# A change to a kernel

A Trainium2 kernel in raw Bass. Each change is traced through the code before it is run; then its result is given, and at the end why.

## The inputs

From the reference program:

~~~python
D_MODEL = 1024
BATCH = 1
SEQ = 256
DEPTH = 1
CTX_LEN = 256
GRID_W = 64
EPS = 1e-6
ATT_HEADS = 8
ATT_KV_HEADS = 2
ATT_GROUP = ATT_HEADS // ATT_KV_HEADS
HEAD_DIM = 128
ROPE_PAIRS_PER_AXIS = HEAD_DIM // 4
ROPE_THETA = 10000.0
Q_BLOCK = 128
GLA_HEADS = 4
GLA_DK = 64
GLA_DV = 128
GLA_RANK = 16
GLA_TAU = 16.0
GLA_CHUNK = 64
HY_WIDTH = 512
HY_ORDER = 2
HY_BANDS = 16
HY_EMB = 1 + 2 * HY_BANDS
HY_FFN = 64
HY_DECAY_SLOW = -math.log(1e-2) / 1.5
HY_DECAY_FAST = -math.log(1e-2) / 0.3
N_EXPERTS = 16
N_GROUPS = 4
EXPERTS_PER_GROUP = N_EXPERTS // N_GROUPS
TOP_K = 2
D_EXPERT = 512
N_BRANCH = 3
ATT_Q_W = ATT_HEADS * HEAD_DIM
ATT_KV_W = ATT_KV_HEADS * HEAD_DIM
GLA_K_W = GLA_HEADS * GLA_DK
GLA_V_W = GLA_HEADS * GLA_DV
KV_SPLITS = (ATT_KV_W, ATT_KV_W, GLA_K_W, GLA_V_W, 2 * GLA_RANK)
REST_SPLITS = (ATT_Q_W, GLA_K_W, GLA_V_W, 3 * HY_WIDTH, N_BRANCH * D_MODEL)
N_KV_COLS = sum(KV_SPLITS)
N_IN = N_KV_COLS + sum(REST_SPLITS)
DEPTH_2 = 2
PLE_DIM = 256
def setup_inputs(seed=0):
    out = dict(first_inputs(seed))
    for name, value in second_inputs(seed + 1).items():
        if name != "x":
            out[name + "_2"] = value
    return out
def setup_inputs(seed=0):
    import zlib
    import numpy as np
    out = dict(_drawn_inputs(seed))
    spreads = {}
    factors = {'q_norm_g': 8.0,
     'k_norm_g': 8.0,
     'gla_ba': 8.0,
     'gla_norm_g': 5.134,
     'hy_conv_b': 4.454,
     'hy_pos_b1': 8.0,
     'hy_sin_freq': 8.0,
     'hy_pos_b2': 5.719,
     'hy_decay': 2.85,
     'ab_q_norm_2': 8.0,
     'ab_kv_norm_2': 8.0,
     'c_subln_2': 8.0,
     'ffn_conv_b_2': 8.0}
    for name, (base, spread) in spreads.items():
        noise = np.random.default_rng([zlib.crc32(name.encode()), seed]).standard_normal(out[name].shape)
        drawn = base * np.exp(spread * noise) if base else spread * noise
        out[name] = jnp.asarray(drawn.astype(out[name].dtype))
    for name, factor in factors.items():
        out[name] = (out[name] * factor).astype(out[name].dtype)
    return out
~~~

## The kernel

This version passes the check below. Parts that the changes do not touch are left out, as marked.

~~~python
from collections import namedtuple
from contextlib import ExitStack
import math
import numpy as np
import concourse.bass as bass
from concourse import mybir
F32 = mybir.dt.float32
I32 = mybir.dt.int32
F32R = mybir.dt.float32r
ALU = mybir.AluOpType
ACT = mybir.ActivationFunctionType
AX = mybir.AxisListType
# ... lines 13 to 20 left out
RAW = 5
RAW_FIRST = 3
WS = 3
AHEAD = 2
# ... lines 25 to 32 left out
Q = (4, 5, 6, 7)
S = (2, 3)
# ... lines 35 to 44 left out
def shape_constants():
# ... lines 46 to 64 left out
    out |= {"Rax": rax, "Ra": ra, "Rb": rb}
# ... lines 66 to 81 left out
    small = ["ident", "ones", "freq", "negt", "row0", "rank", "fold", "eps", "Tf", "Tb", "SGf", "SGb", "SFf", "SFb",
             "Rax", "Ra", "Rb", "cosx", "sinx"]
    at, n = {}, 0
    for k in small:
        at[k] = (n, out[k].shape[1])
# ... lines 87 to 120 left out
for _s, _names in {"sums": ("ps", "tr", "rw", "gr"), "filter_pe": ("ang", "f", "hsm", "hf"),
                   "gla_pe": ("la", "cum", "ke", "kk", "ss", "gs", "go"), "gate_pe": ("rt", "gt", "gb", "tt", "cnt", "gx", "sg", "ptp", "scat", "crw", "rsb"),
                   "down": ("dn", "fd0", "fd1"), "filter_dve": ("anga", "angc", "F", "PM", "hsum", "HF"),
                   "gla_dve": ("GA1", "LAm", "LA", "KE", "KI", "SS", "AT", "YGLA"), "norm_dve": ("ABs", "sqs", "z", "var", "xn", "x1", "wor", "dnr", "pgm", "XRv", "RSS", "RWs", "CRW", "rrd", "xs2"),
                   "gate_dve": ("scr", "GH", "cntv", "idx", "P", "G4", "gates", "GD", "SGT", "GT", "XGl"),
                   "norm_act": ("ssq", "std", "mo", "G", "pga", "XRa", "RSB"), "gate_act": ("S3", "XGh", "PTs", "GB", "fg"), "expert_pe": ("hs", "ht", "ds", "ys"),
                   "filter_act": ("dec", "AB", "hid", "HFa"),
                   "gla_act": ("GKT", "GA", "GV", "LAe", "LAl", "GKK", "GQ", "EN", "KEe", "OG")}.items():
    SHARED.update({_n: _s for _n in _names})
class Book:
    def __init__(self, sem):
# ... lines 132 to 138 stand in the diff
        if not self.final and label not in self.value:
            return self.of(label[0]), 0, 0
        return self.of(label[0]), self.value[label], self.level[label]
    def bank(self, *label):
        return self.banks.get(label, 0)
    def load(self, name, n=1):
        return self.sem("ld_" + name), 16 * n
    def place(self, i):
        if len(self.places) <= i or self.placed_of != len(self.stream):
            wide = next((j for j, p in enumerate(self.stream) if p.place is not None), len(self.stream))
            order = list(range(RAW_FIRST, RAW)) + [(wide + j) % RAW_FIRST for j in range(RAW_FIRST)]
            self.places, count, last = [], [0] * RAW, [None] * RAW
            for j in range(max(i + 1, len(self.stream))):
                s = j % RAW_FIRST if j < wide else order[(j - wide) % RAW]
                count[s] += 1
                self.places.append((s, count[s], last[s]))
                last[s] = j
            self.placed_of = len(self.stream)
        return self.places[i]
# ... lines 158 to 163 stand in the diff
        return self.cuts().index(i) % WS if i < len(self.stream) else 0
    def before(self, i):
        n = self.cuts().index(i)
        return self.cuts()[n - WS] if n >= WS else None
class Program:
    def __init__(self, book, eng):
        self.book, self.eng, self.seen = book, eng, {}
        self.pieces, self.ahead = lambda: 0, lambda level: None
    def up(self, *label, by=1):
        b, s = self.book, SHARED.get(label[0], label[0])
        b.count[s] = b.count.get(s, 0) + by
        b.value[label], b.level[label] = b.count[s], self.pieces()
        return b.of(label[0]), by
    def wait_ge(self, sem, value, level=0):
        self.ahead(level)
        if value > self.seen.get(id(sem), 0):
            self.seen[id(sem)] = value
            self.eng.wait_ge(sem, value)
# ... lines 182 to 186 left out
class Memory:
# ... lines 188 to 203 left out
        at = nc.sbuf_base
        self.arena = sb("arena", ARENA)
        self.pairs = nc.alloc_sbuf_tensor_at("pairs", [128, ARENA], F32R, offset=at)
        self.bank = [ctx.enter_context(nc.psum_tensor(f"bank{i}", [128, 512], F32)) for i in range(8)]
        self.stat_at = {}
        self.lay_out()
    def f(self, o, n, split=None):
        assert o + n <= ARENA
        ap = self.arena[:, o:o + n]
        return ap if split is None else ap.rearrange("p (a b) -> p a b", a=split)
# ... lines 214 to 220 left out
    def cols(self, name, n):
        if name not in self.stat_at:
            o = sum(k for _, k in self.stat_at.values())
# ... lines 224 to 227 left out
    def C(self, name):
        o, n = CAT[name]
        return self.cst[:, o:o + n]
    def vcol(self, name, i=0, n=1):
        return self.vec[:, VOFF[name] + i:VOFF[name] + i + n]
    def lay_out(self):
# ... lines 234 to 311 left out
        self.P = self.pairs[:, 20424:21192].rearrange("p (i n) -> p i n", i=2)
# ... lines 313 to 319 left out
        self.AM, self.RRl = f(ARENA - 1280, 512), f(ARENA - 768, 512)
# ... lines 321 to 324 left out
        self.CSK = f(6144, 512, 2)
# ... lines 326 to 329 left out
        self.QT, self.KT, self.VV = f(b, 2048, 8), f(b + 2048, 2048, 8), f(b + 4096, 2048, 2)
        t1 = [f(512 * i, 512) for i in range(4)]
        e = [f(b + 6144 + 512 * i, 512) for i in range(8)]
        self.PT = [e[4], e[5]]
# ... lines 334 to 336 left out
        self.CQ, self.CSQ, self.CK = f(0, 768, 3), f(768, 768, 3), f(1536, 512, 2)
        self.CR, self.CRR = e[3][:, 0:256], e[3][:, 256:512]
        parts = lambda o, k: self.pairs[:, o:o + 256 * k].rearrange("p (k t) -> p k t", k=k)
        self.CQS = Op(parts(b + 3072, 3), parts(b + 1024, 3), None)
        self.CKS = Op(parts(b + 4608, 2), parts(b + 5632, 2), None)
        self.RNl = self.RNb + e[0:2]
        self.A0 = f(b, 1024, 2)
        self.HFF = pair(b + 1024, 11, "HFF")
        self.XC2 = pair(b + 6144, 8, "XC2")
        self.Ec = [e[0], e[1], t1[0]]
        self.E2c = [e[2], e[3], t1[1]]
        self.RNc = [f(b + 10240, 512), t1[2]]
        self.RCc = [f(6656, 512), t1[3]]
        self.RQc, self.RRc = f(b + 9216, 512), f(b + 9728, 512)
def named(op, name, per=2):
    return Op(op.hi, op.lo, lambda k: ("lo", name, k // per))
def tokens_of(X, i):
    return Op(X.hi[:, :, i * 128:i * 128 + 128], X.lo[:, :, i * 128:i * 128 + 128], X.ready)
def tensor_program(K, M, pe):
    P = Program(K, pe)
    at, up, C, D, bank = K.at, P.up, M.C, M.D, M.bank
    turn, held, taken, late, ahead = {}, {}, [0], [], [AHEAD]
    P.pieces = lambda: taken[0] + ahead[0]
    def mm(o, l, r, start, stop):
        return pe.matmul(o, l, r, start=start, stop=stop, skip_group_check=True)
    def mm3(o, l, r, start, stop):
        mm(o, l[0], r[0], start, False)
        mm(o, l[0], r[1], False, False)
        return mm(o, l[1], r[0], False, stop)
    def chain(o, sides):
        for i, (l, r) in enumerate(sides):
            last = mm(o, l, r, i == 0, i == len(sides) - 1)
# ... lines 369 to 371 left out
    def claim(label, free, among=Q):
        turn[among] = turn.get(among, 0) + 1
        b = among[turn[among] % len(among)]
        if b in held:
            P.wait_ge(*at(*held[b]))
        held[b], K.banks[label] = free, b
        return bank[b]
    def take(src, k0, nk, c0, n, raw=False, place=None):
        i = taken[0]
        taken[0] += 1
# ... lines 382 to 391 left out
        K.used[h.n] = label or ("used", h.n)
        inst.then_inc(*up(*K.used[h.n]))
    def group(name, m0, src, c0, nt, Xs, nk, free, width=128, banks=Q, hook=None, each=None):
        units = [(j, X) for j in range(nt) for X in Xs]
        n = nt * width
        per = min(PIECE // n, nk)
        outs = []
        for k0 in range(0, nk, per):
            kk = min(per, nk - k0)
            h = take(src, k0, kk, c0, n)
            for i in range((len(units) + 1) // 2):
                m = m0 + 2 * i // len(Xs)
                if k0 == 0:
                    outs.append(claim(("pj", name, m), free(m), banks))
                for u, (j, X) in enumerate(units[2 * i:2 * i + 2]):
                    c = slice(j * width, j * width + width)
                    for k in range(kk):
                        P.wait_ge(*at(*X.ready(k0 + k)))
                        last = mm3(outs[i][0:width, u * 256:u * 256 + 256], (h.hi[:, k, c], h.lo[:, k, c]),
                                   (X.hi[:, k0 + k, :], X.lo[:, k0 + k, :]), k0 + k == 0 and u == 0, k0 + k == nk - 1)
                if k0 + kk == nk and 2 * i + 2 < len(units):
                    last.then_inc(*up("pj", name, m))
                if each and 2 * i + 2 < len(units):
                    each()
            if k0 + kk == nk:
                leave(h, last, "pj", name, m)
            else:
                leave(h, last)
            if hook:
                hook()
            if each:
                each()
    def project(name, src, c0, tiles, Xs, nk, free, width=128, banks=Q, hook=None):
        per = 4 // len(Xs) if width == 128 else tiles
        for t0 in range(0, tiles, per):
            group(name, t0, src, c0 + t0 * width, min(per, tiles - t0), Xs, nk, free, width, banks, hook)
    def token_major(name, src, c0, n, blocks, nk, free, banks=Q, hook=None):
        per = 512 // n
        kp = min(PIECE // n, nk)
        outs = [claim(("pj", name, i), free(i), banks) for i in range(0, len(blocks), per)]
        for k0 in range(0, nk, kp):
            h = take(src, k0, kp, c0, n)
            for i, X in enumerate(blocks):
                for k in range(kp):
                    P.wait_ge(*at(*X.ready(k0 + k)))
                    last = mm3(outs[i // per][:, (i % per) * n:(i % per) * n + n],
                               (X.hi[:, k0 + k, :], X.lo[:, k0 + k, :]), (h.hi[:, k, :], h.lo[:, k, :]),
                               k0 + k == 0 and i % per == 0, k0 + k == nk - 1)
                if k0 + kp == nk and i % per == per - 1 and i + 1 < len(blocks):
                    last.then_inc(*up("pj", name, i + 1 - per))
                if hook and i + 1 < len(blocks):
                    hook()
            if k0 + kp == nk:
                leave(h, last, "pj", name, len(blocks) - per)
            else:
                leave(h, last)
            if hook:
                hook()
    def mod_columns():
        while late:
            c = late.pop(0)
# ... lines 453 to 456 left out
            for m in range(4):
                o = 512 * (c % 2) + 128 * m
                last = mm(bank[0][:, 2 * (4 * c + m):2 * (4 * c + m) + 2], M.mrow[0:4, o:o + 128], C("fold")[0:4, :],
                          True, True)
            last.then_inc(*up("modcol", c))
    def mod_chunk(c):
        for k0 in (0, 4):
# ... lines 464 to 467 left out
            for k in range(4):
                for i, x in enumerate((h.hi, h.lo)):
                    last = mm(o[:, :], M.sct[:, 4 * (k0 + k):4 * (k0 + k) + 128], x[:, k, :],
# ... lines 471 to 479 left out
    def mod_whole(c, k0, n, b):
        for k in range(k0, k0 + n):
# ... lines 482 to 486 left out
            last = mm(bank[b][:, :], M.sct[:, 4 * k:4 * k + 128].bitcast(F32), whole[0].hi[:, k % 4, :], k == 0, k == 7)
# ... lines 488 to 491 left out
    def turn_block(key, src, among=Q, parts=1, name=None):
        outs = [claim(("tr", key, j), ("lo", name, j) if name else ("mo", key, j), among) for j in range(4)]
# ... lines 494 to 502 left out
    def rows(key, w, X, nk, r0, tile, ready, first, last_, free, among, order, place=None, label=None, hook=None):
        def tiles(h, k0, i, q):
            if first and k0 == 0:
                claim(("rw", key, i, q), free(i, q), (among[2 * i + q],))
            for k in range(2):
# ... lines 508 to 510 left out
                last = mm3(bank[among[2 * i + q]][:, :], (X.hi[:, x, t], X.lo[:, x, t]), (h.hi[:, k, c], h.lo[:, k, c]),
                           first and k0 + k == 0, last_ and k0 + k == nk - 1)
            return last
        tail = max(0, nk - 4) if last_ else nk
        for k0 in range(0, tail, 2):
            h = take(w, r0 + k0, 2, 0, 1024, place=place)
            for i, q in order:
                last = tiles(h, k0, i, q)
            leave(h, last, *(label if k0 + 2 == nk else ()))
        if last_:
            pieces = [(take(w, r0 + k0, 2, 0, 1024, place=place), k0) for k0 in range(tail, nk, 2)]
            ahead[0] = 1
            for i, q in order:
                if hook and (i, q) == order[3]:
                    hook()
                for h, k0 in pieces:
                    last = tiles(h, k0, i, q)
                    if (i, q) == order[3] and k0 + 2 < nk:
                        leave(h, last)
                if (i, q) == order[3]:
# ... lines 531 to 533 left out
            ahead[0] = AHEAD
    def spread_row(c, among):
        o = claim(("gr", c), ("G", c), among)
# ... lines 537 to 539 left out
        mm(o[:, :], C("fold")[0:5, 0:1].broadcast_to([5, 128]), M.mrow[0:5, x:x + 512], True, True).then_inc(*up("gr", c))
    def norm_sums(key, rq, m, among=S):
        o = claim(("nss", key), ("nn", key), among)
        P.wait_ge(*at("nsq", key))
        for i in range(m):
            last = mm(o[:, i:i + 1], rq[:, 128 * i:128 * i + 128], C("ones")[:, 0:1], True, True)
        last.then_inc(*up("nss", key))
    def norm_spread(key, rr, n):
        P.wait_ge(*at("nro", key))
        P.wait_ge(*at("nrr", key))
        mm(bank[K.bank("nss", key)][:, 0:n], C("ones"), rr, True, True).then_inc(*up("nbc", key))
    def rotate(key, ready, R, src, parts, among=S):
        o = claim(("rot", key), ("rs", key), among)
        P.wait_ge(*at(*ready))
        n = src.shape[1]
        mm(o[0:parts, 0:n], R, src, True, True).then_inc(*up("rot", key))
    ahead[0] = 0
# ... lines 557 to 559 left out
    mm(o[0:64, 0:256], M.w1[0:33, :], M.pemb[0:33, :], True, True).then_inc(*up("ang", 0))
# ... lines 561 to 563 left out
    mm(o[0:64, 0:256], M.w2[0:64, :], M.hid[0:64, :], True, True).then_inc(*up("ang", 1))
    mod_whole(0, 0, 4, 1)
    for o_ in range(2):
        for i in range(2):
# ... lines 568 to 570 left out
            for q in (2 * o_, 2 * o_ + 1):
# ... lines 572 to 574 left out
                mm(o[:, :], M.hid[0:64, i * 128:i * 128 + 128], M.w3[0:64, q * 512:q * 512 + 512], True,
# ... lines 576 to 595 left out
    ahead[0] = AHEAD
# ... lines 597 to 599 left out
    W = D["w_in"]
    HL, HR = M.HL, M.HR
    def input_columns(c, *hooks):
        hooks = list(hooks)
        group(("u", c), 0, W, 3104 + 512 * c, 4, (HL,), 8, lambda m: ("uv", 4 * c + m + 1),
              hook=lambda: hooks.pop(0)())
# ... lines 606 to 625 left out
    def queries(m0, *hooks):
        hooks = list(hooks)
        group("aq", m0, W, 1312 + m0 * 128, 4, (HL,), 8, lambda m: ("rn", "aq", m), hook=lambda: hooks.pop(0)())
    def query_sums(m0, among):
        keys = [("aq", m0 + 2 * i) for i in range(2)]
        o = claim(("nss", keys[0]), ("nn", keys[1]), among)
        K.banks[("nss", keys[1])] = K.banks[("nss", keys[0])]
        for i, key in enumerate(keys):
            P.wait_ge(*at("nsq", key))
            for j in range(4):
                last = mm(o[:, 4 * i + j:4 * i + j + 1], M.RQq[i][:, 128 * j:128 * j + 128], C("ones")[:, 0:1], True, True)
            last.then_inc(*up("nss", key))
    def query_spread(m):
        before = ("aq", m - 2)
# ... lines 640 to 644 left out
    def query_turn(m, among):
        rotate(("aq", m), ("nn", ("aq", m)), C("Rax"), M.QR[:, m:m + 2, :].rearrange("p a t -> p (a t)"), 128, among)
# ... lines 647 to 664 left out
    project("ak", W, 0, 2, (HL, HR), 8, lambda m: ("rn", "ak", m))
# ... lines 666 to 668 left out
    steps = [lambda: [norm_sums(("ak", h), M.RQa[h], 4, (4 + h,)) for h in range(2)], lambda: query_turn(2, (2,)),
             lambda: [norm_spread(("ak", h), M.RRa[h], 512) for h in range(2)],
             lambda: [rotate(("ak", h), ("nn", ("ak", h)), C("Rax"), M.RNa[h][:, 0:256], 128) for h in range(2)]]
    token_major("av", W, 256, 256, tokens, 8, lambda i: ("VVa", i), (6, 7), lambda: steps.pop(0)())
    query_sums(4, (1,))
    def scores(u):
        h, i = u // 2, u % 2
        o = claim(("s", "a", u), ("ex", "a", u), (4 + u % 2,))
        P.wait_ge(*at("roped", ("ak", h // 4)))
# ... lines 678 to 685 stand in the diff
        last.then_inc(*up("pt", name, u))
    def weighed(u):
        h = u // 2
        o = claim(("y", "a", u), ("YA", "a", u), (2 + u % 2,))
        P.wait_ge(*at("VVa", 2))
        P.wait_ge(*at("PT", "a", u))
# ... lines 692 to 694 left out
    for i in range(16 + 3):
        if i < 16:
            scores(i)
        if 2 <= i < 16 + 2:
            flip("a", i - 2, M.Ea[(i - 2) % 3], (0, 1, 2, 3))
# ... lines 700 to 705 left out
    project("gk", W, 512, 2, (HL, HR), 8, lambda m: ("GKT", m))
    project("ga", W, 1184, 1, (HL, HR), 8, lambda m: ("GA", m))
    token_major("gv", W, 768, 512, tokens, 8, lambda i: ("GV", i))
    for i in range(4):
# ... lines 710 to 713 left out
        mm(o[:, :], M.GA[64:128, i * 128:i * 128 + 128], M.W2[64:128, :], True, True).then_inc(*up("la", i))
# ... lines 715 to 722 left out
    project("gq", W, 2336, 2, (HL,), 8, lambda m: ("GQ",))
    for d, name in enumerate(("Tf", "Tb")):
        o = claim(("cum", d), ("EN", d))
        P.wait_ge(*at("LA", 3))
        for j in range(2):
            for i in range(2):
                x, f = j * 256 + i * 128, d * 256 + j * 128
                last = mm(o[:, x:x + 128], M.LA[:, i, f:f + 128], C(name), True, True)
# ... lines 731 to 742 left out
    def states():
# ... lines 744 to 752 left out
        for n in range(3):
            for d in range(2):
# ... lines 755 to 757 left out
                for j in range(2):
                    last = mm(o[:, j * 256:j * 256 + 256], M.KE[r, c // 2, d, j * 128:j * 128 + 128],
# ... lines 760 to 762 left out
    group("og", 0, W, 2592, 4, (HL,), 8, lambda m: ("OG", m), banks=(2, 3), each=lambda: steps.pop(0)())
    def in_chunks(h):
# ... lines 765 to 768 left out
        for d in range(2):
            for i in range(2):
                x, t = (d * 2 + i) * 128, slice(i * 128, i * 128 + 128)
                last = mm(o[:, x:x + 128], M.EN[p, d, j, t], M.EP[p, d, j, t], True, True)
        last.then_inc(*up("gs", h))
    def gla_out(h):
# ... lines 775 to 777 left out
        if hh == 0:
            claim(("go", j), ("rn", "g", j), (2 + j,))
# ... lines 780 to 782 left out
        for i in range(2):
            for d in range(2):
                mm(o[:, x0 + i * 128:x0 + i * 128 + 128], M.GV[:, i, h * 128:h * 128 + 128], am[:, d, i, :],
# ... lines 786 to 788 left out
        for d in range(2):
            for c in range(4):
                last = mm(o[:, x0 + c * 64:x0 + c * 64 + 64], M.SS[p, d, j, c, :], M.EP[p, d, j, c * 64:c * 64 + 64],
# ... lines 792 to 805 left out
    def branch_gates(t0, steps):
        group("bg", t0, W, 4640 + 128 * t0, 4, (HL,), 8, lambda m: ("BG", m), banks=(6, 7) if t0 < 8 else Q,
              hook=lambda: steps.pop(0)())
    def long_branch(t0, step):
        group("hy", t0, D["w_br_hy"], 128 * t0, 4, (M.YH,), 4, lambda m: ("mt", 0, m), banks=(6, 7), hook=step)
# ... lines 811 to 816 left out
    def router_shift():
# ... lines 818 to 820 left out
        mm(o[:, 0:16], C("ones"), M.RSS, True, True).then_inc(*up("crw"))
# ... lines 822 to 841 left out
    H2S, H2T, A4, EX = M.H2S, M.H2T, (0, 1, 2, 3), ("moe_w_gate", "moe_w_up", "moe_w_down")
    def route(b, j):
# ... lines 844 to 848 left out
        for k in range(4 * j, 4 * j + 4):
            last = mm(o[:, 0:16], M.XR[:, k, b * 128:b * 128 + 128], M.RWs[:, k, :], k == 0, k == 7)
        if j:
            last.then_inc(*up("rt", b))
    def counts():
# ... lines 854 to 856 left out
        mm(o[:, 0:8], C("ones"), hot, True, True)
        mm(o[:, 8:16], C("SFb"), hot, True, True).then_inc(*up("cnt"))
# ... lines 859 to 866 left out
    def way_back():
        o = claim(("rsb",), ("RSB",), (2, 3))
        P.wait_ge(*at("rrd"))
        mm(o[:, 0:256], C("ones"), M.RRd, True, True).then_inc(*up("rsb"))
# ... lines 871 to 886 left out
    def spread():
# ... lines 888 to 893 left out
        for e0 in (0, 2):
            o = claim(("gb", e0), ("GB", e0), (0, 1))
            P.wait_ge(*at("GT"))
            for j in range(2):
                last = mm(o[:, j * 256:j * 256 + 256], C("ident")[0:4, e0 + j:e0 + j + 1].broadcast_to([4, 128]),
# ... lines 899 to 926 left out
        X = M.HDS[u % 2]
# ... lines 928 to 941 left out
    def scatter():
        for i in range(2):
            for q in range(2):
                o = claim(("rw", "dn", i, q), ("dnr", i, q), (2 * i + q,))
                P.wait_ge(*at("PTs", 1))
                for s in range(3):
                    P.wait_ge(*at("lo", "Y", (s, q)))
                    for x in (M.Y[s].hi, M.Y[s].lo):
                        last = mm(o[:, :], M.BACK[:, s, i * 128:i * 128 + 128], x[:, q, :], s == 0 and x is M.Y[s].hi, False)
# ... lines 951 to 973 left out
    def down(e):
        rows("dn", D[EX[2]][e::4], M.HD[e % 2], 4, 0, lambda k: k, lambda k: ("lo", f"HD{e}", k // 2),
                   False, e == 3, None, A4, HALVES, 3, ("dn", e))
    ahead[0] = 0
# ... lines 978 to 989 left out
    ahead[0] = AHEAD
# ... lines 991 to 1003 left out
    for e in range(1, 5):
        if e < 4:
            hidden(e)
        if e == 1:
            for c in (10, 11):
                spread_row(c, (2, 3))
# ... lines 1010 to 1018 stand in the diff
            last = mm(o[:, i * 256:i * 256 + 256], q[:, i * 128:i * 128 + 128], k, True, True)
        last.then_inc(*up(("s", "t")[b < 4], name, u))
    def weighed_half(name, u, col, among):
        o = claim(("y", name, u), ("YA", name, u), among)
        p = slice(64 * (u % 2), 64 * (u % 2) + 64)
        P.wait_ge(*at("PT", name, u))
        chain(o[p, 0:256], [(M.VV[:, j, col:col + 64], M.PT[u % 2][:, j * 256:j * 256 + 256])
# ... lines 1026 to 1029 left out
    def turn_tokens(key, name):
        ahead[0] = 1
        for b in range(2):
            for j in range(2):
                o = claim(("tr", key, b, j), ("lo", name, b, j), A4)
# ... lines 1035 to 1039 left out
        ahead[0] = AHEAD
    def ffn(i, X):
# ... lines 1042 to 1065 left out
        def down_rows(c, m0, nk):
            rows(("fd", i), wd, M.HFF, nk, m0, lambda k: (m0 + k) % 11, lambda k: ("lo", f"HFF{i}", m0 + k),
                 c == 0, c == 4, lambda b, q: ("z", ("ln", i, 1), b, q), A4, BLOCKS, None, (f"fd{i}", c))
# ... lines 1069 to 1077 left out
    def after_mixer(i, X):
# ... lines 1079 to 1083 left out
        rows(("pg", i), D["ple_w_gate"][i], X, 8, 0, lambda k: k, lambda k: ("lo", f"XSf{i}", 1, k // 4), True, True,
             lambda b, q: ("pga", i, b, q), A4, HALVES)
    mixed = [Op(M.XS.hi, M.XS.lo, lambda k: ("lo", "XSm0", k if k >= 4 else k // 2)), named(M.XS, "XSm1")]
    W = D["ab_w_in"]
    X = named(M.XS, "XS0")
    group("bq", 0, W, 0, 4, (X,), 8, lambda m: ("rn", "bq", m))
    group("bk", 0, W, 512, 4, (X,), 8, lambda m: ("rn", "bk", m),
          hook=(lambda hooks: lambda: hooks.pop(0)())([lambda: turn_group("bq", 0, C("Ra"), M.RNb), lambda: None]))
    token_major("bv", W, 1024, 512, [tokens_of(X, i) for i in range(2)], 8, lambda i: ("VV", "b", i))
    turn_group("bk", 0, C("Ra"), M.RNb)
    units = iter(range(8 + 3))
    def local_step():
        i = next(units)
        if i < 8:
# ... lines 1098 to 1100 left out
            pair_scores("b", i, M.QT[p, i // 2, :], M.KT[p, i // 2, :], 4 + i % 2, ("ms", i))
        if 2 <= i < 8 + 2:
            flip("b", i - 2, M.Eb[(i - 2) % 3], (0, 2, 1, 3))
        if i >= 3:
            P.wait_ge(*at("VV", "b", 1))
            weighed_half("b", i - 3, 64 * (i - 3), ((i - 3) % 2,))
    def latent_sums():
        o = claim(("nss", "latent"), ("nn", "latent"), (2,))
        P.wait_ge(*at("sqs"))
        for c, X2 in enumerate((M.CSQ, M.CSK)):
# ... lines 1111 to 1122 stand in the diff
    local_step()
    latent_sums()
    local_step()
    norm_spread("latent", M.RRl, 512)
    local_step()
    P.wait_ge(*at("CRz"))
    rotate(("kr", 0), ("CR",), C("Rb")[0:96, 0:96], M.CR[0:96, :], 96, (3,))
    local_step()
    ahead[0] = AHEAD
    local_step()
    def lq_turn(m0):
        for m in (m0, m0 + 2):
            rotate(("lq", m), ("rn", "lq", m), C("Rb")[0:96, 0:96], M.RNl[m // 2][0:96, :], 96, A4)
    CQS, CKS = named(M.CQS, "CQS"), named(M.CKS, "CKS")
    group("lq", 0, D["ab_w_q_up"], 0, 8, (CQS,), 3, lambda m: ("rn", "lq", m), width=96)
    h = take(D["ab_w_kv_up"], 0, 2, 0, 1024)
    for h0 in range(0, 8, 2):
        o = claim(("kn", h0), ("KTl", h0), A4)
# ... lines 1141 to 1150 left out
    for i in range(2):
        o = claim(("vl", i), ("VV", "l", i), Q)
# ... lines 1153 to 1159 left out
    for i in range(8 + 3):
        if i < 8:
# ... lines 1162 to 1164 left out
            pair_scores("l", i, M.QT[0:96, i, :], M.KT[0:96, i, :], 4 + i % 2, ("ex", "l", i))
        if 2 <= i < 8 + 2:
            flip("l", i - 2, M.Eb[(i - 2) % 3], (0, 2, 1, 3))
        if i >= 3:
            P.wait_ge(*at("VV", "l", 1))
# ... lines 1170 to 1172 left out
    W = D["c_w_qkv"]
    X = named(M.XC2, "XC2")
    order = [("cq", 0, 0), ("cq", 4, 512), ("ck", 0, 1024), ("ck", 4, 1536)]
    for n, (name, m0, c0) in enumerate(order):
        hooks = [lambda: None, lambda: None]
        if n:
            before, b0, _ = order[n - 1]
# ... lines 1180 to 1212 stand in the diff
    at, up, C, D, w = K.at, P.up, M.C, M.D, P.wait_ge
    n_cut = [0]
    def cut_until(level):
        while n_cut[0] < min(level, len(K.stream)):
            i = n_cut[0]
            n_cut[0] += 1
            p = K.stream[i]
            if not p.raw:
                n, both = p.nk * p.n, M.cut[K.slot(i)]
                w(*at("hi_w", i)[:2])
                v.tensor_tensor(both[:, PIECE:PIECE + n], M.raw[K.place(i)[0]][:, 0:n], both[:, 0:n].bitcast(F32),
                                ALU.subtract).then_inc(*up("lo_w", i))
    P.ahead, P.pieces = cut_until, lambda: n_cut[0]
# ... lines 1226 to 1240 left out
    def condition():
# ... lines 1242 to 1244 left out
        v.tensor_copy(M.sct[:, 32:156], M.sc[:, 0, 0:1].broadcast_to([128, 124])).then_inc(*up("v2"))
# ... lines 1246 to 1300 left out
    cut_until(3)
# ... lines 1302 to 1311 left out
    cut_until(5)
    filter_out(1)
    magnitudes()
    cut_until(8)
# ... lines 1316 to 1336 left out
    def input_columns(c):
        for m0 in (0, 2):
            src = M.bank[K.bank("pj", ("u", c), m0)]
            w(*at("uva", 4 * c + m0 + 1))
            for j in range(2):
                m = 4 * c + m0 + j
                conv(m, src[:, j * 256:j * 256 + 256], M.UV[:, m, :], "hy_conv_w", m, 24 + m, "uv", m)
    def products(o):
        for j in range(2):
            R, I = M.XF[:, j, :], M.XF[:, 2 + j, :]
# ... lines 1347 to 1353 left out
            v.tensor_tensor(M.YF[:, j, :], R, a, ALU.mult).then_inc(*up("v"))
# ... lines 1355 to 1357 left out
            v.tensor_tensor(M.YF[:, 2 + j, :], R, bb, ALU.mult).then_inc(*up("v"))
# ... lines 1359 to 1662 left out
    def places():
# ... lines 1664 to 1719 left out
    first = next((j for j, p in enumerate(K.stream) if p.place is not None), 0)
# ... lines 1721 to 1723 left out
    places()
# ... lines 1725 to 1733 left out
    cut_until(first + 1)
# ... lines 1735 to 1738 left out
    cut_until(first + 2)
# ... lines 1740 to 1826 left out
    cut_until(n_cut[0] + 1)
# ... lines 1828 to 1845 left out
    def turned(name, n_groups, dst, cos, sin, RN, RC, lo=0, hi=128, first=0):
        for m0 in range(first, n_groups, 4):
            for m in (m0, m0 + 2):
                x = RN[m // 2 % len(RN)]
                w(*at("rn", name, m))
                turn_cos(x[lo:hi, :] if hi < 128 else x, dst[lo:hi, m:m + 2, :] if hi < 128 else dst[:, m:m + 2, :],
                         cos[lo:hi, :], 2)
            for m in (m0, m0 + 2):
# ... lines 1854 to 1856 left out
    turned("bq", 4, M.QT, M.cosA, M.sinA, M.RNb, M.RCb)
    turned("bk", 4, M.KT, M.cosA, M.sinA, M.RNb, M.RCb)
    def masked(u):
        E = M.Eb[u % 3]
        w(*K.load("am"))
        w(*at("s", "b", u))
        if u >= 3:
            w(*at("pt", "b", u - 3))
        v.scalar_tensor_tensor(out=E, in0=M.bank[K.bank("s", "b", u)][:, :], scalar=0.125, in1=M.AM,
                               op0=ALU.mult, op1=ALU.add).then_inc(*up("ms", u))
        w(*at("ms", u))
        exponents("b", u, E, 2, 1.0)
    def counted(u):
        E = M.Eb[u % 3]
        w(*at("ex", "b", u))
# ... lines 1872 to 1889 stand in the diff
    w(*at("nbc", "latent"))
    for key, x, nk, gname, c0 in (("lq", M.CQ, 3, "ab_q_norm_2", 0), ("lk", M.CK, 2, "ab_kv_norm_2", 256)):
        for k in range(nk):
            v.scalar_tensor_tensor(out=x[:, k, :], in0=x[:, k, :], scalar=M.vcol(gname, k), in1=sums[:, c0:c0 + 256],
                                   op0=ALU.mult, op1=ALU.mult).then_inc(*(up("nn", "latent") if c0 and k == nk - 1 else
                                                                          up("pn", key, k)))
    w(*at("CR"))
    w(*at("rots", 1))
    v.tensor_tensor(M.CRR[64:96, :].unsqueeze(1), M.CR[64:96, :].unsqueeze(1), wide(M.cosB[64:96, :], 1),
# ... lines 1899 to 1903 left out
    turn_sin(("kr", 0), M.CRR[64:96, :].unsqueeze(1), M.sinB[64:96, :], M.RCb[0], 1, 64, 96)
# ... lines 1905 to 1907 left out
    turned("lq", 4, M.QT, M.cosB, M.sinB, M.RNl, M.RCb, 0, 96)
    w(*at("pj", "lq", 6))
    w(*at("roped", ("kr", 0)))
    v.tensor_copy(M.KT[64:96, :, :], wide(M.CRR[64:96, :], 8)).then_inc(*up("KTr"))
    turned("lq", 8, M.QT, M.cosB, M.sinB, M.RNl, M.RCb, 0, 96, 4)
    for i in range(8 + 1):
# ... lines 1914 to 1916 left out
        if i >= 1:
            w(*at("ex", "l", i - 1))
# ... lines 1919 to 2016 left out
    turned("cq", 8, M.QT, M.cosA, M.sinA, M.RNc, M.RCc)
    turned("ck", 8, M.KT, M.cosA, M.sinA, M.RNc, M.RCc)
    def differ(u):
        E, E2 = M.Ec[u % 3], M.E2c[u % 3]
        l, l2 = M.cols(("c", u, "l"), 2), M.cols(("e", u, "l"), 2)
        w(*at("ex", "c", u))
        w(*at("ex", "e", u))
        v.reciprocal(l2, l2).then_inc(*up("v"))
        v.reciprocal(l, l).then_inc(*up("v2"))
# ... lines 2026 to 2031 left out
        w(*at("v2"))
        w(*at("v"))
        for i in range(2):
            x = slice(i * 256, i * 256 + 256)
            v.scalar_tensor_tensor(out=E[:, x], in0=E[:, x], scalar=l[:, i:i + 1], in1=E2[:, x], op0=ALU.mult,
                                   op1=ALU.add).then_inc(*(up("en", "c", u) if i else up("v")))
    for i in range(8 + 5):
        if i < 8:
            w(*at("s", "c", i))
            exponents("c", i, M.bank[K.bank("s", "c", i)][:, :], 2, 0.125)
            w(*at("t", "c", i))
# ... lines 2043 to 2048 stand in the diff
            j = (i - 6) // 2
            x = M.MX[:, 2 * j:2 * j + 2, :]
            normed(("c", j), x.rearrange("p a t -> p (a t)"), SLN)
            cut_lo("XSm1", j, M.XS.lo[:, 2 * j:2 * j + 2, :], x, M.XS.hi[:, 2 * j:2 * j + 2, :])
    after_mixer(1)
def scalar_program(K, M, a):
    P = Program(K, a)
    at, up, C, D, w = K.at, P.up, M.C, M.D, P.wait_ge
    n_cut = [0]
    def cut_until(level):
        while n_cut[0] < min(level, len(K.stream)):
            i = n_cut[0]
            n_cut[0] += 1
            p = K.stream[i]
            if not p.raw:
                n = p.nk * p.n
                w(*K.landed(i))
                if K.before(i) is not None:
                    w(*at(*K.used.get(K.before(i), ("used", -1)))[:2])
                a.activation(M.cut[K.slot(i)][:, 0:n], M.raw[K.place(i)[0]][:, 0:n], ACT.Copy).then_inc(*up("hi_w", i))
    P.ahead, P.pieces = cut_until, lambda: n_cut[0]
# ... lines 2070 to 2104 left out
    cut_until(3)
# ... lines 2106 to 2128 left out
    cut_until(5)
    filter_out(1)
    cut_until(6)
    mod_row(1)
    cut_until(7)
    mod_row(2, 0)
    cut_until(8)
# ... lines 2136 to 2150 left out
    def input_columns(c):
        for m0 in (0, 2):
            w(*at("pj", ("u", c), m0))
            for j in range(2):
                m = 4 * c + m0 + j
                a.activation(M.UV[:, m, :], M.bank[K.bank("pj", ("u", c), m0)][:, j * 256:j * 256 + 256], ACT.Identity,
# ... lines 2157 to 2182 left out
    def norm_copy(name, m, x, rq, *free):
        key = (name, m)
        a.activation(x, M.bank[free[0]][:, 0:512], ACT.Copy).then_inc(*up("rn", name, m))
        w(*at("rn", name, m))
# ... lines 2187 to 2194 left out
    def queries(m0):
        for i in range(2):
            m = m0 + 2 * i
            w(*at("pj", "aq", m))
            norm_copy("aq", m, M.QR[:, m:m + 2, :].rearrange("p a t -> p (a t)"), M.RQq[i], K.bank("pj", "aq", m))
    def query_roots_of(m0):
        w(*at("nss", ("aq", m0 + 2)))
        for i in range(2):
            norm_root(("aq", m0 + 2 * i), query_roots[i], EPS, 4 * i)
# ... lines 2204 to 2209 left out
    for h in range(2):
        w(*at("pj", "ak", h))
        norm_copy("ak", h, M.RNa[h], M.RQa[h], K.bank("pj", "ak", h))
# ... lines 2213 to 2215 left out
    for i in (0, 2):
        w(*at("pj", "av", i))
        a.activation(M.VVa[:, i:i + 2, :], M.bank[K.bank("pj", "av", i)][:, :].rearrange("p (i n) -> p i n", i=2),
                     ACT.Copy).then_inc(*up("VVa", i))
    query_roots_of(4)
    def weights(name, u, src, E, g, scale, full=True):
# ... lines 2222 to 2224 left out
        for i in range(g):
            x = slice(i * n, i * n + n)
            label = up("ex", name, u) if i == g - 1 else up("a")
            if full:
                a.activation(E[:, x], src[:, x], ACT.Exp, bias=nm[:, i:i + 1], scale=scale,
                             accum_out=l[:, i:i + 1]).then_inc(*label)
            else:
                a.activation(E[:, x], src[:, x], ACT.Exp, bias=nm[:, i:i + 1], scale=scale).then_inc(*label)
    def flipped(name, u, PT):
        w(*at("pt", name, u))
        if u >= 2:
            w(*at("y", name, u - 2))
        a.activation(PT[u % 2], M.bank[K.bank("pt", name, u)][:, :], ACT.Copy).then_inc(*up("PT", name, u))
    for i in range(16 + 3):
        if i < 16:
            if i >= 3:
                w(*at("pt", "a", i - 3))
# ... lines 2242 to 2249 left out
    for m in range(2):
        w(*at("pj", "gk", m))
        a.activation(M.GKT[:, m, :], M.bank[K.bank("pj", "gk", m)][:, :], ACT.Copy).then_inc(*up("GKT", m))
    w(*at("pj", "ga", 0))
    a.activation(M.GA[96:128, :], M.bank[K.bank("pj", "ga", 0)][96:128, :], ACT.Copy).then_inc(*up("GA", 0))
    for i in range(4):
        w(*at("pj", "gv", i))
        a.activation(M.GV[:, i, :], M.bank[K.bank("pj", "gv", i)][:, :], ACT.Copy).then_inc(*up("GV", i))
# ... lines 2258 to 2262 left out
        a.activation(lw, lw, ACT.Exp, scale=-1.0).then_inc(*up("a"))
    w(*at("a"))
    for i in range(4):
        a.activation(M.LW[i], M.LW[i], ACT.Ln, bias=1.0).then_inc(*up("LAl", i))
# ... lines 2267 to 2271 left out
    a.activation(M.GQ, M.bank[K.bank("pj", "gq", 0)][:, :].rearrange("p (j t) -> p j t", j=2), ACT.Copy).then_inc(*up("GQ"))
# ... lines 2273 to 2292 left out
    def branch_gate(m, dst):
        w(*at("pj", "bg", m))
        a.activation(dst, M.bank[K.bank("pj", "bg", m)][:, :].rearrange("p (j t) -> p j t", j=2),
# ... lines 2296 to 2310 left out
    for j in range(4):
        if j == 2:
            w(*at("pj", "gl", 6))
# ... lines 2314 to 2342 left out
    first = next((j for j, p in enumerate(K.stream) if p.place is not None), 0)
    for k in range(8):
        if k in (3, 6):
            cut_until(first + k // 3)
# ... lines 2347 to 2435 left out
    def copied(name, m, dst, before=None, rows=128):
        w(*at("pj", name, m))
        if before:
            w(*at("roped", before))
        a.activation(dst[0:rows, :], M.bank[K.bank("pj", name, m)][0:rows, :], ACT.Copy).then_inc(*up("rn", name, m))
    def values(name, tag, dst):
        for i in range(2):
            w(*at("pj", name, i))
            a.activation(dst(i), M.bank[K.bank("pj", name, i)][:, :], ACT.Copy).then_inc(*up("VV", tag, i))
# ... lines 2445 to 2448 left out
    values("bv", "b", lambda i: M.VV[:, i, 0:512])
# ... lines 2450 to 2454 left out
    def latent(m0):
        w(*at("pj", "lc", m0))
        for j in range(min(2, 5 - m0)):
            a.activation(CQK[m0 + j], M.bank[K.bank("pj", "lc", m0)][:, j * 256:j * 256 + 256],
                         ACT.Copy).then_inc(*(up("LC", m0) if j or m0 == 4 else up("a")))
# ... lines 2460 to 2466 left out
    for i in range(8 + 3):
# ... lines 2468 to 2471 left out
        if 2 <= i < 8 + 2:
            flipped("b", i - 2, M.PT)
        if i >= 3:
            half_out("b", i - 3, (i - 3) // 2)
        if 3 <= i < 6:
            latent(2 * i - 6)
        if i == 5:
# ... lines 2479 to 2484 stand in the diff
        if i == 9:
            for name, x, nk, dst, key in (("CQS", M.CQ, 3, M.CQS, ("pn", "lq", 2)), ("CKS", M.CK, 2, M.CKS, ("nn", "latent"))):
                w(*at(*key))
                for j in range((nk + 1) // 2):
# ... lines 2489 to 2495 left out
    for h0 in range(0, 8, 2):
        w(*at("kn", h0))
        a.activation(M.KT[0:64, h0:h0 + 2, :], M.bank[K.bank("kn", h0)][0:64, :].rearrange("p (j t) -> p j t", j=2),
                     ACT.Copy).then_inc(*up("KTl", h0))
    for i in range(2):
        w(*at("vl", i))
        a.activation(M.VV[:, i, 0:512], M.bank[K.bank("vl", i)][:, :], ACT.Copy).then_inc(*up("VV", "l", i))
    for i in range(8 + 3):
        if i < 8:
            if i >= 3:
                w(*at("pt", "l", i - 3))
            weights("l", i, M.bank[K.bank("s", "l", i)], M.Eb[i % 3], 2, 96 ** -0.5)
        if 2 <= i < 8 + 2:
            flipped("l", i - 2, M.PT)
# ... lines 2510 to 2516 left out
    def layer_norm(i, which, dst):
# ... lines 2518 to 2523 left out
        def first(b, j):
# ... lines 2525 to 2528 left out
        first(0, 0)
        root(1)
        first(0, 1)
        first(1, 0)
        first(1, 1)
# ... lines 2534 to 2563 left out
                w(*at("rw", ("pg", i), b, q))
                a.activation(M.SGM[:, b, 512 * q:512 * q + 512], M.bank[K.bank("rw", ("pg", i), b, q)][:, :],
                             ACT.Sigmoid).then_inc(*up("pga", i, b, q))
    after_mixer(0)
    turned_parts("x3", "XC2", M.XC2)
# ... lines 2569 to 2582 stand in the diff
            j = (i - 4) // 2
            w(*at("y", "c", 2 * j + 1))
            norm_copy("c", j, M.MX[:, 2 * j:2 * j + 2, :].rearrange("p a t -> p (a t)"), M.RQc, 0)
        if i >= 5 and i % 2 == 1:
            norm_root(("c", (i - 5) // 2), roots[0], 1e-5)
        if i >= 5 and i % 2 == 0:
            j = (i - 6) // 2
# ... lines 2590 to 2593 left out
    P = Program(K, sp)
    at, up, D, w = K.at, P.up, M.D, P.wait_ge
# ... lines 2596 to 2603 left out
        if p.place is not None and p.place not in groups:
# ... lines 2605 to 2612 left out
        s, _, before = K.place(i)
# ... lines 2614 to 2628 left out
def gpsimd_program(K, M, g):
    P = Program(K, g)
    at, up, D, w = K.at, P.up, M.D, P.wait_ge
# ... lines 2632 to 2644 left out
    g.dma_start(M.AM, D["amask"]).then_inc(*up("ld_am", by=16))
    g.dma_start(M.LP.rearrange("p a b -> p (a b)"), D["c_lambda"].partition_broadcast(128)).then_inc(*up("ld_lp", by=16))
    for n, (i, which) in enumerate(((0, 0), (0, 1), (1, 0), (1, 1))):
# ... lines 2648 to 2662 left out
        M = Memory(nc, ctx, D, out)
        K = Book(sem)
# ... lines 2665 to 2669 left out
        K.count, K.final = {}, True
# ... lines 2671 to 2686 left out
def arrays(x):
# ... lines 2688 to 2694 left out
    blocks = lambda v: v.reshape(2, 128, 1024).transpose(1, 0, 2)
    d["xT"], d["ctxT"] = blocks(a["x"]), blocks(a["ctx"])
# ... lines 2697 to 2726 left out
~~~

## The check

Each version is built for the chip and then run in the instruction-level simulator with its race detector on. The run must end, and the outputs must be finite and agree with the reference within bounds. A version can fail by a data race, a semaphore race, a deadlock, NaN or inf, wrong values, a read of memory that it has not written, or a refusal by the build. The simulator fills memory that was never written with NaN and refuses most reads of bytes that still belong to an earlier tile.

## Change 1, to the kernel above

~~~diff
--- before.py
+++ after.py
@@ -132,7 +132,7 @@
         self.sem = sem
         self.value, self.level, self.banks, self.used = {}, {}, {}, {}
         self.stream, self.count, self.final = [], {}, False
-        self.places, self.placed_of = [], 0
+        self.places, self.placed_of, self.mark = [], 0, {}
     def of(self, family):
         return self.sem(SHARED.get(family, family))
     def at(self, *label):
@@ -158,6 +158,8 @@
     def landed(self, i):
         s, n, _ = self.place(i)
         return self.sem(f"raw{s}"), 16 * n
+    def from_mark(self, name, n):
+        return self.mark.get(name, 0) + n
     def cuts(self):
         return [i for i, p in enumerate(self.stream) if not p.raw]
     def slot(self, i):
@@ -678,8 +680,8 @@
         P.wait_ge(*at("KTa", h // 4))
         P.wait_ge(*at("roped", ("aq", h // 2 * 2)))
         mm(o[:, :], M.QTa[:, h, i * 128:i * 128 + 128], M.KTa[:, h // 4, :], True, True).then_inc(*up("s", "a", u))
-    def flip(name, u, E, order):
-        o = claim(("pt", name, u), ("PT", name, u), (6 + u % 2,))
+    def flip(name, u, E, order, b=None):
+        o = claim(("pt", name, u), ("PT", name, u), (b or 6 + u % 2,))
         P.wait_ge(*at("en", name, u))
         for j, x in enumerate(order):
             last = turned(o[:, j * 128:j * 128 + 128], E[:, x * 128:x * 128 + 128])
@@ -1010,9 +1012,9 @@
             scatter()
         down(e - 1)
     turn_block("x2", M.XT, parts=2, name="XS0")
-    def turn_group(name, m0, R, RN):
+    def turn_group(name, m0, R, RN, among=A4):
         for i in range(2):
-            rotate((name, m0 + 2 * i), ("rn", name, m0 + 2 * i), R, RN[(m0 // 2 + i) % 2], 128, A4)
+            rotate((name, m0 + 2 * i), ("rn", name, m0 + 2 * i), R, RN[(m0 // 2 + i) % 2], 128, among)
     def pair_scores(name, u, q, k, b, free):
         o = claim((("s", "t")[b < 4], name, u), free, (b,))
         for i in range(2):
@@ -1111,12 +1113,14 @@
             for i in range(2):
                 last = mm(o[:, 2 * c + i:2 * c + i + 1], X2[:, 0, 128 * i:128 * i + 128], C("ones")[:, 0:1], True, True)
         last.then_inc(*up("nss", "latent"))
-    ahead[0] = 1
+    ahead[0] = 0
+    K.mark["lc"] = taken[0]
     local_step()
     group("lc", 0, W, 1536, 4, (X,), 8, lambda m: ("LC", m), banks=(2, 3), each=local_step)
-    group("lc", 4, W, 2048, 1, (X,), 8, lambda m: ("LC", m), banks=(2,), each=local_step)
+    first = K.bank("pj", "lc", 0) or 2
+    group("lc", 4, W, 2048, 1, (X,), 8, lambda m: ("LC", m), banks=(first,), each=local_step)
     h = take(W, 0, 8, 1952, 256)
-    o = claim(("kr",), ("CR",), (3,))
+    o = claim(("kr",), ("CR",), (5 - first,))
     for k in range(8):
         last = mm3(o[0:96, 0:256], (h.hi[:, k, 160:256], h.lo[:, k, 160:256]), (X.hi[:, k, :], X.lo[:, k, :]), k == 0, k == 7)
     leave(h, last, "kr")
@@ -1180,33 +1184,41 @@
             hooks[0] = lambda before=before, b0=b0: turn_group(before, b0, C("Ra"), M.RNc)
         group(name, m0, W, c0, 4, (X,), 8, lambda m: ("rn", name, m), hook=lambda: hooks.pop(0)())
     blocks = [tokens_of(X, i) for i in range(2)]
-    token_major("cv", W, 2048, 512, blocks, 8, lambda i: ("VV", "c", i))
-    turn_group("ck", 4, C("Ra"), M.RNc)
-    token_major("cw", W, 2560, 512, blocks, 8, lambda i: ("VV", "d", i))
     def c_weighed(u):
         if u % 2 == 0:
             claim(("y2", u // 2), ("rn", "c", u // 2), (0,))
         x = 256 * (u % 2)
         P.wait_ge(*at("PT", "c", u))
-        P.wait_ge(*at("VV", "d", 1))
+        P.wait_ge(*at("VV", "c" if u < 4 else "d", 1))
         for j in range(2):
             last = mm(bank[0][:, x:x + 256], M.VV[:, j, 128 * u:128 * u + 128], M.PT[u % 2][:, j * 256:j * 256 + 256],
                       j == 0 and u % 2 == 0, j == 1)
         last.then_inc(*up("y", "c", u))
-    for i in range(8 + 5):
+    differential_units = iter(range(8 + 5))
+    def differential_step():
+        i = next(differential_units)
         if i < 8:
             P.wait_ge(*at("roped", ("cq", i // 2 * 2)))
             P.wait_ge(*at("roped", ("ck", i // 2 * 2)))
             pair_scores("c", i, M.QT[0:64, i, :], M.KT[0:64, i, :], 4 + i % 2, ("ex", "c", i))
-            pair_scores("c", i, M.QT[64:128, i, :], M.KT[64:128, i, :], 2 + i % 2, ("ex", "e", i))
+            pair_scores("c", i, M.QT[64:128, i, :], M.KT[64:128, i, :], 2, ("ex", "e", i))
         if 2 <= i < 8 + 2:
-            flip("c", i - 2, M.Ec[(i - 2) % 3], (0, 2, 1, 3))
+            flip("c", i - 2, M.Ec[(i - 2) % 3], (0, 2, 1, 3), 6)
         if 3 <= i < 8 + 3:
             c_weighed(i - 3)
         if i >= 5 and i % 2 == 1:
             norm_sums(("c", (i - 5) // 2), M.RQc, 4, (1,))
         if i >= 5 and i % 2 == 0:
             norm_spread(("c", (i - 6) // 2), M.RRc, 512)
+    K.mark["cv"] = taken[0]
+    hooks = [lambda: turn_group("ck", 4, C("Ra"), M.RNc, (4, 5)), differential_step, differential_step, differential_step]
+    ahead[0] = 0
+    token_major("cv", W, 2048, 512, blocks, 8, lambda i: ("VV", "c", i), (3, 7), lambda: hooks.pop(0)())
+    token_major("cw", W, 2560, 512, blocks, 8, lambda i: ("VV", "d", i), (3, 7), differential_step)
+    for i in range(5):
+        differential_step()
+    ahead[0] = AHEAD
+    differential_step()
     after_mixer(1, M.XS)
 def vector_program(K, M, v):
     P = Program(K, v)
@@ -1872,18 +1884,22 @@
         divided("b", u, E, 2)
     LR = M.cols("latent_roots", 4)
     v.memset(M.CR[0:64, :], 0.0).then_inc(*up("CRz"))
+    def latent_squares():
+        w(*at("sq", "lk", 0))
+        v.tensor_tensor(M.CSQ[:, 0, :], M.CSQ[:, 0, :], M.CSQ[:, 1, :], ALU.add).then_inc(*up("v"))
+        v.tensor_tensor(M.CSK[:, 0, :], M.CSK[:, 0, :], M.CSK[:, 1, :], ALU.add).then_inc(*up("v2"))
+        w(*at("v"))
+        w(*at("v2"))
+        v.tensor_tensor(M.CSQ[:, 0, :], M.CSQ[:, 0, :], M.CSQ[:, 2, :], ALU.add).then_inc(*up("sqs"))
     for i in range(8 + 1):
+        if i == 6:
+            latent_squares()
         if i < 8:
             masked(i)
         if i >= 1:
             counted(i - 1)
-        if i == 6:
-            w(*at("sq", "lk", 0))
-            v.tensor_tensor(M.CSQ[:, 0, :], M.CSQ[:, 0, :], M.CSQ[:, 1, :], ALU.add).then_inc(*up("v"))
-            v.tensor_tensor(M.CSK[:, 0, :], M.CSK[:, 0, :], M.CSK[:, 1, :], ALU.add).then_inc(*up("v2"))
-            w(*at("v"))
-            w(*at("v2"))
-            v.tensor_tensor(M.CSQ[:, 0, :], M.CSQ[:, 0, :], M.CSQ[:, 2, :], ALU.add).then_inc(*up("sqs"))
+        if i in (1, 3, 5):
+            cut_until(K.from_mark("lc", 3 + i // 2))
         if i == 7:
             norm_spread("latent", LR, M.RRl)
     sums = M.bank[2]
@@ -2043,6 +2059,8 @@
             exponents("e", i, M.bank[K.bank("t", "c", i)][:, :], 2, 0.125)
         if 1 <= i <= 8:
             differ(i - 1)
+        if i in (1, 3, 6, 8):
+            cut_until(K.from_mark("cv", {1: 3, 3: 4, 6: 5, 8: 6}[i]))
         if i >= 5 and i % 2 == 1:
             norm_spread(("c", (i - 5) // 2), roots[0], M.RRc)
         if i >= 5 and i % 2 == 0:
@@ -2479,6 +2497,8 @@
             for key, x, x2, m in (("lq", M.CQ, M.CSQ, 2), ("lk", M.CK, M.CSK, 4)):
                 w(*at("LC", m))
                 a.activation(x2, x, ACT.Square).then_inc(*up("sq", key, 0))
+        if i in (0, 2, 4, 6):
+            cut_until(K.from_mark("lc", 3 + i // 2))
         if i == 6:
             w(*at("kr"))
             a.activation(M.CR[64:96, :], M.bank[K.bank("kr")][64:96, 0:256], ACT.Copy).then_inc(*up("CR"))
@@ -2569,14 +2589,18 @@
     order = [("cq", 0), ("cq", 2), ("cq", 4), ("cq", 6), ("ck", 0), ("ck", 2), ("ck", 4), ("ck", 6)]
     for n, (name, m) in enumerate(order):
         copied(name, m, M.RNc[n % 2], order[n - 2] if n >= 2 else None)
-    values("cv", "c", lambda i: M.VV[:, i, 0:512])
-    values("cw", "d", lambda i: M.VV[:, i, 512:1024])
     for i in range(8 + 5):
         if i < 8:
             if i >= 3:
                 w(*at("pt", "c", i - 3))
             weights("c", i, M.bank[K.bank("s", "c", i)], M.Ec[i % 3], 2, 0.125)
             weights("e", i, M.bank[K.bank("t", "c", i)], M.E2c[i % 3], 2, 0.125)
+        if i in (0, 2, 5, 7):
+            cut_until(K.from_mark("cv", {0: 3, 2: 4, 5: 5, 7: 6}[i]))
+        if i == 1:
+            values("cv", "c", lambda j: M.VV[:, j, 0:512])
+        if i == 5:
+            values("cw", "d", lambda j: M.VV[:, j, 512:1024])
         if 2 <= i < 8 + 2:
             flipped("c", i - 2, M.PT)
         if i >= 4 and i % 2 == 0 and i < 8 + 3:
~~~

### Trace

1. The diff, hunk by hunk.
 - `Book` gains `mark` and `from_mark`, a piece index plus an offset.
 - `flip` takes an optional bank `b`.
 - `turn_group` takes `among`.
 - Latent section: `ahead[0]` goes from 1 to 0, mark "lc" is recorded, `first` picks bank 2 or 3 for "lc" 4, and "kr" goes to bank `5 - first`.
 - Differential section: the 13-trip loop becomes `differential_step`, hooked into "cv" and "cw" on banks (3, 7). The second scores now use only bank 2 and the flips only bank 6; `c_weighed` waits "c" or "d".
 - Vector: `latent_squares` moves to the head of trip 6; explicit cuts at "lc" and "cv".
 - Scalar: explicit cuts; `values` for "cv" and "cw" move into trips 1 and 5.

2. Piece counts. `PIECE` is not printed, but `rows` takes 2 x 1024 and `mod_whole` takes four k of 512, so 2048 fits. "lc" 0 then has two pieces (m, m+1), "lc" 4 one (m+2), "kr" one (m+3). Steps: one before, four in "lc" 0, one after "lc" 4, five after "kr": 11, matching `range(8 + 3)`.

3. Can the latent cuts deadlock? With `WS = 3`, piece m+3 needs piece m used.
 - Scalar trip 0 cuts through m+2, needing m-1 at most, which the PE finished earlier.
 - Scalar trip 2 cuts m+3. Piece m is left before local step 2, and the weights of trip 2 depend on step 2.
 - Scalar trip 4 cuts m+4, needing m+1, left before step 4. Trip 6 cuts m+5, needing "lc" 4, left before step 5.
 - Vector trips 1, 3 and 5 cut what scalar cut in trips 0, 2 and 4. No cycle appears.

4. Banks of the latent part. The four "lc" 0 tiles claim both banks of (2, 3). `first` holds "LC" 0, so `claim` waits on that before "lc" 4; bank `5 - first` holds "LC" 2, awaited before "kr". `latent_sums` then claims bank 2, waiting "LC" 4 or "CR". "CR" is written in scalar trip 6, after `kr`, which the PE issues before step 6. Neither value of `first` closes a loop.

5. Is the moved `latent_squares` early enough and safe? It waits `("sq", "lk", 0)`, raised in scalar trip 5 after "LC" 4, whose projection precedes step 5. Vector trip 6 therefore proceeds. The third add follows waits on both "v" and "v2", so the same-engine read after write is guarded.

6. Hook counts of the differential part. `token_major` with n = 512 has two pieces and two blocks: one hook after block 0 and one after the piece. "cv" uses four: `turn_group`, steps 0, 1, 2. "cw" uses steps 3 to 6. Five follow, then one more: 13. `b or 6 + u % 2` with b = 6 gives bank 6.

7. PSUM reuse. "cv" claims 7 then 3; "cw" claims 7 and 3 again after `VV "c"`, written in scalar trip 1. That trip needs the end of "cv", which is before step 2. Second scores i+1 in bank 2 wait `("ex", "e", i)`. Flip u in bank 6 waits `PT` of u-1. For u < 4, `c_weighed` reads columns 128u, below 512, exactly what `values("cv", ...)` fills. These close.

8. Which SBUF bytes do the moved steps now write while "cv" and "cw" are running? The layout lines are:
 `e = [f(b + 6144 + 512 * i, 512) for i in range(8)]`
 `self.XC2 = pair(b + 6144, 8, "XC2")`
 `self.Ec = [e[0], e[1], t1[0]]`, `self.E2c = [e[2], e[3], t1[1]]`, `self.PT = [e[4], e[5]]`.
 The list e covers b+6144 to b+10240. XC2 is eight k tiles of 256 tokens, hi and lo: 8 x 256 x 2 = 4096 columns, b+6144 to b+10240. `RNc` starts at b+10240, which agrees. The body of `pair` is left out; whichever order it uses, the first 2048 columns hold XC2 data, so e[0] to e[3] lie on it.

9. Is XC2 still read then? `X = named(M.XC2, "XC2")` and `blocks = [tokens_of(X, i) ...]` feed both `token_major` calls; each block reads `X.hi[:, k0 + k, :]` and `X.lo`. The old order finished both projections before the first score, so their readers preceded every E write. The new order puts step 0 after only the first of four pieces.

10. First trip by hand, assuming hi first. Step 0 raises `("s", "c", 0)` and `("t", "c", 0)`. The vector engine takes maxima, then scalar runs `weights("c", 0, ..., M.Ec[0])` and `weights("e", 0, ..., M.E2c[0])`. These write e[0] (hi k 0, 1) and e[2] (hi k 4, 5). The PE meanwhile goes directly to piece mark+1, whose block 0 reads hi k 4 to 7.

11. Does a wait order them? Before `E2c[0]` is written, scalar waits only on work from step 0. The cut to mark+3 comes after the weights and needs just piece mark-1 used. The PE's next wait on scalar is the bank-2 claim of step 1, `("ex", "e", 0)`, issued after block 0. Block 0's waits are `X.ready`, long satisfied, and the piece cuts, which do not involve `weights`. So the PE's reads of k 4, 5 and scalar's writes of e[2] have no order. The Trainium skill states that engines run in parallel and synchronize only through semaphores, so queue position on the PE gives scalar nothing.

12. Would another layout of `pair` rescue it? With hi and lo alternating per k, e[2] holds k 4 and is still read by piece mark+1. Later trips add to it: `PT[0]` is e[4], written at scalar trip 2, while "cw" still reads all of XC2. "cw" would also multiply exponentials in place of hi k 0, 1, so its values would be spoiled even in orders that semaphores do fix.

13. Weighing. The latent cuts, banks and hook counts close. The fault met first is the unordered scalar write of `E2c[0]` against PE reads of XC2 in the second "cv" piece, present on every schedule; wrong values would follow behind it. The race detector should report a data race in SBUF.

Verdict before the run: it fails with a data race (chance of passing: 4 in 100).

### Result

The version failed with a data race.

~~~text
RaceCondition: Single-core race (core 0)
WRITE(arena) without proper synchronization with prior op READ(pairs_50) which is PE instruction #7428, but this WRITE is only synchronized with PE instructions through #7426.
Prior Instruction I-8268 :  PE Matmult out=[dt.float32@bank7_set:[[512, 128], [1, 512]]] in=[dt.float32r@cut2_set+2048:[[4096, 128], [1, 512]], dt.float32r@pairs_50_set+16384:[[24320, 128], [1, 128]]] start_tensor_calc=False stop_tensor_calc=False tile_size=(128, 128) tile_position=(0, 0) 
Current Instruction I-14361 : ACT Activation wait:S[s_nm]>=34 out=[dt.float32@arena_set+16384:[[24320, 128], [1, 256]], dt.float32@stat_set+391:[[640, 128], [1, 1]]] in=[dt.float32@bank2_set:[[512, 128], [1, 256]], dt.float32@stat_set+379:[[640, 128], [1, 1]], 0.125, 0] func=ActivationFunctionType.Exp  update:S[s_a]++1
~~~

## Trying a fix

Steps 10 and 11 found it: the Exp write to arena column 16384 is `E2c[0]`, and PE read #7428 is `XC2.hi` k 4 in cv's second piece, beyond synchronized #7426. Early exponents need `t1`; writes onto `XC2` must follow that half's last read in "cw".

~~~diff
--- before.py
+++ after.py
@@ -346,6 +346,6 @@
         self.HFF = pair(b + 1024, 11, "HFF")
         self.XC2 = pair(b + 6144, 8, "XC2")
-        self.Ec = [e[0], e[1], t1[0]]
-        self.E2c = [e[2], e[3], t1[1]]
+        self.Ec = [t1[0], t1[2], e[0]]
+        self.E2c = [t1[1], t1[3], e[1]]
         self.RNc = [f(b + 10240, 512), t1[2]]
         self.RCc = [f(6656, 512), t1[3]]
@@ -1212,9 +1212,10 @@
             norm_spread(("c", (i - 6) // 2), M.RRc, 512)
     K.mark["cv"] = taken[0]
-    hooks = [lambda: turn_group("ck", 4, C("Ra"), M.RNc, (4, 5)), differential_step, differential_step, differential_step]
+    hooks = [lambda: turn_group("ck", 4, C("Ra"), M.RNc, (4, 5)), differential_step, differential_step, lambda: None,
+             lambda: None, differential_step, differential_step, differential_step]
     ahead[0] = 0
     token_major("cv", W, 2048, 512, blocks, 8, lambda i: ("VV", "c", i), (3, 7), lambda: hooks.pop(0)())
-    token_major("cw", W, 2560, 512, blocks, 8, lambda i: ("VV", "d", i), (3, 7), differential_step)
-    for i in range(5):
+    token_major("cw", W, 2560, 512, blocks, 8, lambda i: ("VV", "d", i), (3, 7), lambda: hooks.pop(0)())
+    for i in range(7):
         differential_step()
     ahead[0] = AHEAD
~~~

Units 0 and 1 stay off `XC2`. Step 2 follows cw's first piece, the last reader of k 0 to 3, so `e[0]`, `e[1]` and `PT` are free; step 4 follows the last piece, before `RQc`. Steps total 2 + 3 + 7 + 1 = 13. The level of `("s", "c", 3)` makes the vector engine cut mark+3 before waiting. The main risk is a left-out writer of `t1[2]` or `t1[3]` that expects them free after the rotations. Chance of passing: 77 in 100.

The patched version passed the check.

The pass confirms that the race on `XC2` is gone; the patched version was not run on a chip. It cures the fault by placement and by piece order, though each hunk was not tested alone. It gives up hooks: five steps instead of seven start from the two projections, and two hooks are empty. That hi and lo are stored one after the other in `pair` rests on a left-out body; the run is consistent with it.

## Why change 1 failed

The rule that decides it, from the Trainium skill: engines run in parallel and synchronize only through semaphores. Before the change no differential score was issued until "cv" and "cw" had read `M.XC2`, so the scalar engine's wait, in the message on `s_nm` and thus behind the scores by way of the vector engine, also covered those reads. The two `values` calls, which wait on the projections themselves, stood before the loop and covered them too. The change kept the first wait but moved the scores ahead of the reads, and moved the `values` calls into trips 1 and 5. A chip could multiply exponentials too; not run.

The trace in hindsight. The forecast was right. Steps 8 to 11 decided it. Step 12 has one false detail: "With hi and lo alternating per k, e[2] holds k 4". At 512 columns per k, e[2] would hold k 2, which piece mark+1 (k 4 to 7) does not read, though "cw" would later. Step 10's hi-first assumption rested on the left-out `pair` body; the equal offsets 16384 support it.

Step 12's `PT[0]` on e[4] was a real second fault: the patched version leaves it there and issues step 2 after the first "cw" piece. The trace did not name `RQc` and `RRc`, at b+9216 and b+9728, also inside XC2; there step 4 now comes after the last "cw" piece. The passing run, which keeps the cuts and banks, supports steps 3 to 5 and the banks of step 7; step 6's hook positions were changed.

To carry over. When work is moved ahead of reads that formerly finished first, as the attention steps were here, compare the address range of every buffer that the work writes with the operands still to be read, and look for a wait that orders each overlapping write on another engine after the read.
